# A change to a kernel

A Trainium2 kernel in raw Bass. Each change is traced through the code before it is run; then its result is given, and at the end why.

## The inputs

From the reference program:

~~~python
D_MODEL = 1024
BATCH = 1
SEQ = 256
DEPTH = 2
N_MIXERS = 2
N_A_LAYERS = (DEPTH + 1) // 2
N_B_LAYERS = DEPTH // 2
S5_WIDTH = D_MODEL // 2
S5_GROUP = 16
S5_GROUPS = S5_WIDTH // S5_GROUP
S5_STATE = 64
DT_MIN = 0.001
DT_MAX = 0.1
SB_HEAD_DIM = 64
SB_HEADS = D_MODEL // SB_HEAD_DIM
Q_BLOCK = 128
D_FF = 7 * D_MODEL // 2
N_EXPERTS = 8
TOP_K = 2
NORM_EPS = 1e-6
kernel_name = "hybrid_s5_stickbreaking_moe_sandwich_adaln"
_drawn_inputs = setup_inputs
def setup_inputs(seed: int = 0) -> dict:
    key = jax.random.key(seed)
    ks = jax.random.split(key, 24)
    f32 = jnp.float32
    def nrm(k, shape, std):
        return std * jax.random.normal(k, shape, f32)
    d, w, g, p, hh = D_MODEL, S5_WIDTH, S5_GROUPS, S5_STATE, S5_GROUP
    return {
        "x": nrm(ks[0], (BATCH, SEQ, d), 1.0),
        "c": nrm(ks[1], (BATCH, d), 1.0),
        "ada_w": nrm(ks[2], (DEPTH, d, 6 * d), d ** -0.5),
        "ada_b": nrm(ks[3], (DEPTH, 6 * d), 0.02),
        "norm_g": 1.0 + nrm(ks[4], (DEPTH, 4, d), 0.02),
        "s5_w_in": nrm(ks[5], (N_A_LAYERS, d, w), d ** -0.5),
        "s5_lambda_re": -0.5 + nrm(ks[6], (N_A_LAYERS, g, p), 0.01),
        "s5_lambda_im": math.pi * jnp.arange(p, dtype=f32) + nrm(ks[7], (N_A_LAYERS, g, p), 0.01),
        "s5_b_re": nrm(ks[8], (N_A_LAYERS, g, p, hh), (2.0 * hh) ** -0.5),
        "s5_b_im": nrm(ks[9], (N_A_LAYERS, g, p, hh), (2.0 * hh) ** -0.5),
        "s5_c_re": nrm(ks[10], (N_A_LAYERS, g, hh, p), 0.5 ** 0.5),
        "s5_c_im": nrm(ks[11], (N_A_LAYERS, g, hh, p), 0.5 ** 0.5),
        "s5_d": nrm(ks[12], (N_A_LAYERS, g, hh), 1.0),
        "s5_log_step": jax.random.uniform(ks[13], (N_A_LAYERS, g), f32,
                                          math.log(DT_MIN), math.log(DT_MAX)),
        "s5_w_out": nrm(ks[14], (N_A_LAYERS, w, 2 * d), w ** -0.5),
        "sb_w_qkv": nrm(ks[15], (N_B_LAYERS, d, 3 * d), d ** -0.5),
        "sb_w_out": nrm(ks[16], (N_B_LAYERS, d, d), d ** -0.5),
        "ffn_w_gate_up": nrm(ks[17], (N_A_LAYERS, d, 2 * D_FF), d ** -0.5),
        "ffn_w_down": nrm(ks[18], (N_A_LAYERS, D_FF, d), D_FF ** -0.5),
        "moe_w_router": nrm(ks[19], (N_B_LAYERS, d, N_EXPERTS), d ** -0.5),
        "moe_b_router": nrm(ks[20], (N_B_LAYERS, N_EXPERTS), 0.01),
        "moe_w_gate_up": nrm(ks[21], (N_B_LAYERS, N_EXPERTS, d, 2 * D_FF), d ** -0.5),
        "moe_w_down": nrm(ks[22], (N_B_LAYERS, N_EXPERTS, D_FF, d), D_FF ** -0.5),
    }
def setup_inputs(seed=0):
    import zlib
    import numpy as np
    out = dict(_drawn_inputs(seed))
    spreads = {}
    factors = {}
    for name, (base, spread) in spreads.items():
        noise = np.random.default_rng([zlib.crc32(name.encode()), seed]).standard_normal(out[name].shape)
        drawn = base * np.exp(spread * noise) if base else spread * noise
        out[name] = __import__('jax').numpy.asarray(drawn.astype(out[name].dtype))
    for name, factor in factors.items():
        out[name] = (out[name] * factor).astype(out[name].dtype)
    return out
~~~

## The kernel

This version passes the check below. Parts that the changes do not touch are left out, as marked.

~~~python
import math
from contextlib import ExitStack
import concourse.bass as bass
from concourse import mybir
F32 = mybir.dt.float32
F32R = mybir.dt.float32r
I32 = mybir.dt.int32
U32 = mybir.dt.uint32
ALU = mybir.AluOpType
ACT = mybir.ActivationFunctionType
AX = mybir.AxisListType
P = 128
D = 1024
KD = D // P
# ... lines 15 to 17 left out
NBLK = W5 // P
HG = 16
NS = 64
TPB = 4
NT = NBLK * TPB
# ... lines 23 to 26 left out
NE = 8
# ... lines 28 to 37 left out
G_BANK, U_BANK, T_BANK, S_BANK, Y_BANK = 0, 1, 2, 3, 4
# ... lines 39 to 73 left out
    return N_MOE + {2: 3, 3: 4, 4: 2}.get(g, g)
def pair_turn(p, what, f):
    return p * (PER_PAIR // RING) + pair_place(what, f) // RING
# ... lines 77 to 89 stand in the diff
            return ctx.enter_context(nc.sbuf_tensor(name, shape, dt))
        def sem(name):
            return ctx.enter_context(nc.semaphore(name))
        ps = ctx.enter_context(nc.psum_tensor("ps", [P, 8, 512], F32))
        x_sb = sb("x_sb", [P, TT, D])
        hn = sb("hn", [P, TT, D])
        ident = sb("ident", [P, P])
        ones = sb("ones", [P, P])
        tri = sb("tri", [P, 2 * P])
        incl, strict = tri[:, 0:P], tri[:, P:2 * P]
# ... lines 100 to 113 stand in the diff
        with ExitStack() as first:
            ring, hT, gg, junk, tbuf, arena = (first.enter_context(nc.sbuf_tensor(name, shape, F32)) for name, shape in (
                ("ring", [P, RING, GRAN]), ("hT", [P, KD, SEQ]), ("gg", [P, D]), ("junk", [P, D]), ("tbuf", [P, D]),
                ("arena", [P, ARENA])))
        with ExitStack() as second:
            def sb2(name, shape):
                return second.enter_context(nc.sbuf_tensor(name, shape, F32))
# ... lines 121 to 125 left out
        with ExitStack() as third:
            def sb3(name, shape):
                return third.enter_context(nc.sbuf_tensor(name, shape, F32))
# ... lines 129 to 137 left out
        def view(at, shape):
            n = math.prod(shape)
            names = [f"d{i}" for i in range(len(shape))]
            ap = arena[:, at:at + n]
            if len(shape) == 1:
                return ap
            return ap.rearrange(f"p ({' '.join(names)}) -> p {' '.join(names)}",
                                **{k: v for k, v in zip(names, shape)})
        class Place:
            def __init__(self):
                self.at = 0
            def __call__(self, *shape):
                v = view(self.at, shape)
# ... lines 151 to 154 left out
        resp = pl(2, NT, CHUNK + 1, 32)
        toep = pl(TPB, NBLK, P)
        at_u = pl.at
        uT = pl(NT, NC)
        cosT, sinT, magT = pl(NT, NC), pl(NT, NC), pl(NT, NC)
# ... lines 160 to 167 stand in the diff
        yT = hT[:, 0:NBLK, :]
        u_raw = hn[:, 0, :].rearrange("p (b j c) -> p b j c", b=NBLK, j=CHUNK)
        yg = cosT
        lags = tbuf[:, 0:896].rearrange("p (b k h) -> p b k h", b=NBLK, k=2 * CHUNK - 1)
        skips = tbuf[:, 896:1024].rearrange("p (b h) -> p b h", b=NBLK)
        same = rows[:, 512:544]
# ... lines 174 to 177 left out
        silu_ff = junk[:, :].rearrange("p (c n) -> p c n", c=2)
# ... lines 179 to 205 left out
        sg2 = c32[:, :, :].rearrange("p a b -> p (a b)")
# ... lines 207 to 211 left out
        scT2 = gw_flat[:, 0:SEQ]
        g2 = gw_flat[:, SEQ:SEQ + TT * W2].rearrange("p (t n) -> p t n", n=W2)
        gw2 = ysb_flat[:, 0:TT * 3 * P].rearrange("p (t n) -> p t n", n=3 * P)
# ... lines 215 to 224 stand in the diff
        part_out, mod_ps, mod_out, mod_done = sem("part_out"), sem("mod_ps"), sem("mod_out"), sem("mod_done")
        ss_done, rs_done, ry_done, xn_done, hT_ps, hT_act, hT_dve = (
            sem("ss_done"), sem("rs_done"), sem("ry_done"), sem("xn_done"), sem("hT_ps"), sem("hT_act"), sem("hT_dve"))
        x_new, ys_done, yw_done, diag_done, gg_ps = sem("x_new"), sem("ys_done"), sem("yw_done"), sem("diag_done"), sem("gg_ps")
# ... lines 229 to 236 stand in the diff
            sem("v_ps"), sem("rot_done"), sem("resp_dve"), sem("state_done"), sem("resp_done"), sem("toep_ps"),
            sem("toep_done"), sem("y5_ps"))
        gelu_done, wo_ps, sig_done, glu_done = sem("gelu_done"), sem("wo_ps"), sem("sig_done"), sem("glu_done")
        gate1_done, up1_done = sem("gate1_done"), sem("up1_done")
        silu_done, act_done, tr_done, aT_done = sem("silu_done"), sem("act_done"), sem("tr_done"), sem("aT_done")
        whi_done, wlo_done, xhi_done, xlo_done, ahi_done = (
            sem("whi_done"), sem("wlo_done"), sem("xhi_done"), sem("xlo_done"), sem("ahi_done"))
        qk_done, v_out, zsize_done = sem("qk_done"), sem("v_out"), sem("zsize_done")
        q_xhi, q_xlo, q_whi, q_wlo, q_half, plain_done = (
            sem("q_xhi"), sem("q_xlo"), sem("q_whi"), sem("q_wlo"), sem("q_half"), sem("plain_done"))
        z_ps, exp_done, ln_done, sp_done, spm_done = (
            sem("z_ps"), sem("exp_done"), sem("ln_done"), sem("sp_done"), sem("spm_done"))
        sfx_ps, wexp_done, w_done, o_ps, o_done = (
            sem("sfx_ps"), sem("wexp_done"), sem("w_done"), sem("o_ps"), sem("o_done"))
        lg_ps, lmax_done, pexp_done, sel_done, rank_ps, route_done = (
            sem("lg_ps"), sem("lmax_done"), sem("pexp_done"), sem("sel_done"), sem("rank_ps"), sem("route_done"))
        weighted_done, xe_dve = sem("weighted_done"), sem("xe_dve")
        pick_done, onehot_done, xe_ps, xe_act, st_ps, st_done = (
            sem("pick_done"), sem("onehot_done"), sem("xe_ps"), sem("xe_act"), sem("st_ps"), sem("st_done"))
        ysb_act, ysb_dve, sc_ps, sc_done = sem("ysb_act"), sem("ysb_dve"), sem("sc_ps"), sem("sc_done")
        m_silu, m_act, m_tr, m_aT = sem("m_silu"), sem("m_act"), sem("m_tr"), sem("m_aT")
        t_gate, t_up, t_down, t_silu, t_act, t_tr, t_aT = (
            sem("t_gate"), sem("t_up"), sem("t_down"), sem("t_silu"), sem("t_act"), sem("t_tr"), sem("t_aT"))
        h0_read, a3_done = sem("h0_read"), sem("a3_done")
        tables_done, first_x, first_ps = sem("tables_done"), sem("first_x"), sem("first_ps")
        xe1_ps, xe1_done = sem("xe1_ps"), sem("xe1_done")
        pick2_done, onehot2_done, xe2_ps, xe2_scaled, xe2_done = (
# ... lines 264 to 281 stand in the diff
        MODS_OF = ((0, 0), (0, 6), (1, 0), (1, 6))
        def pcol(i):
            return par[:, i, :]
# ... lines 285 to 290 left out
        def g_cols(s, post):
            return cols[:, C_G:C_G + 64].rearrange("p (k r) -> p k r", r=8)[:, :, 2 * s + post]
# ... lines 293 to 304 left out
        def turned(s, k):
            dst, src = hT[:, k, :], ps[:, Y_BANK + k // 2, 256 * (k % 2):256 * (k % 2) + 256]
# ... lines 307 to 387 left out
        def _(sp):
            def load(n, dst, src, turn=None):
                turn = n // RING if turn is None else turn
                above(sp, used[n % RING], turn)
                sp.dma_start(dst, src).then_inc(landed[n % RING], 16)
            def cols512(w, at):
                return w[:, at:at + 512].rearrange("(k p) n -> p k n", p=P)
# ... lines 395 to 401 stand in the diff
                load_ada(0, r)
            wait_landed(sp, ada_place(0, 2))
            load(N_WIN, gran8(N_WIN), cols512(s5_w_in[0], 0))
            for r in range(4, 8):
                load_ada(0, r)
            for h in range(2):
                load(WOUT_PLACES[h], gran4(WOUT_PLACES[h]),
                     s5_w_out[0][:, D * h:D * h + D].rearrange("(k p) n -> p k n", p=P))
            for r in range(8, MODS):
                load_ada(0, r)
            load(ff_place(0), gran8(ff_place(0)), cols512(ffn_w_gate_up[0], 0))
# ... lines 413 to 445 left out
            sp.wait_ge(route_done, 1)
# ... lines 447 to 463 left out
            for tt in range(TT):
                sp.wait_ge(x_new, 7 + tt)
                sp.dma_start(out[0][P * tt:P * tt + P, :], x_sb[:, tt, :]).then_inc(out_written, 16)
            sp.wait_ge(out_written, 16 * TT)
        @block.gpsimd
        def _(pool):
            count = [0]
            def link(ins):
                count[0] += 1
                ins.then_inc(pool_step, 1)
                pool.wait_ge(pool_step, count[0])
            link(pool.memset(ones[:, :], 1.0))
            pool.affine_select(out=ident[:, :], in_=ones[:, :], compare_op=ALU.is_equal, fill=0.0, base=0,
                               pattern=[[-1, P]], channel_multiplier=1).then_inc(consts_done, 1)
            pool.affine_select(out=incl[:, :], in_=ones[:, :], compare_op=ALU.is_ge, fill=0.0, base=0,
                               pattern=[[-1, P]], channel_multiplier=1).then_inc(consts_done, 1)
            pool.affine_select(out=strict[:, :], in_=ones[:, :], compare_op=ALU.is_gt, fill=0.0, base=0,
                               pattern=[[1, P]], channel_multiplier=-1).then_inc(consts_done, 1)
# ... lines 482 to 484 left out
            pool.affine_select(out=pairs[:, :], in_=pairs[:, :], compare_op=ALU.is_ge, fill=0.0, base=63,
                               pattern=[[64, 2]], channel_multiplier=-1).then_inc(consts_done, 1)
            pool.iota(steps[:, :], [[1, SEQ]], base=0, channel_multiplier=0,
                      allow_small_or_imprecise_dtypes=True).then_inc(consts_done, 1)
            link(pool.memset(half[:, :], -0.5))
            pool.wait_ge(consts_done, 5)
# ... lines 491 to 496 left out
            def mod_bias(layer, lo, hi, subs):
                pool.wait_ge(mod_out, (MODS * layer + hi) // 2)
                m = modc[:, layer, lo:hi, :]
                ins = pool.tensor_tensor(m, m, adab[:, :, MODS * layer + lo:MODS * layer + hi].rearrange("p j r -> p r j"),
# ... lines 501 to 503 left out
                    return
                link(ins)
                for s in subs:
# ... lines 507 to 513 stand in the diff
                link(pool.tensor_tensor(lane_sum, lane_sum, ident[:, 64:64 + NE], ALU.add))
                pool.tensor_tensor(lane_sum, lane_sum, ident[:, 96:96 + NE], ALU.add).then_inc(tables_done, 1)
            def expert_tables():
                pool.memset(scT, 0.0).then_inc(st_done, 1)
# ... lines 518 to 520 left out
                for i, w in enumerate((32, 64)):
                    pool.tensor_copy(slots[:, i, 0:P].rearrange("p (g s) -> p g s", s=w),
                                     steps[:, 0:w].unsqueeze(1).to_broadcast([P, P // w, w])).then_inc(tables_done, 1)
                pool.tensor_copy(slots[:, 2, 0:P], steps[:, 0:P]).then_inc(tables_done, 1)
                pool.tensor_copy(slots[:, 2, P:].rearrange("p (g s) -> p g s", s=32),
# ... lines 526 to 533 stand in the diff
            mod_bias(0, 4, 6, ())
            for s in range(4):
                if s:
                    inverse_norm(s, ss_done, rs_done, 0, 8)
# ... lines 538 to 548 left out
                if s == 2:
                    router_lanes()
                if s == 0:
# ... lines 552 to 572 stand in the diff
                    if s == 0:
                        act.wait_ge(x_in, 16)
                    else:
# ... lines 576 to 578 left out
            def hT_evict(s, parts=(0, 1, 4, 5)):
                act.wait_ge(mod_done, s + 1)
                for k in parts:
                    act.wait_ge(hT_ps, 4 * s + k // 2 + 1)
                    dst, src = turned(s, k)
                    act.activation(dst, src, ACT.Identity, bias=shift_col(s, k), scale=scale_c[:, s, k:k + 1]
# ... lines 585 to 597 left out
            def ada_part(i):
                for r in (0, 1):
                    wait_used(act, ada_place(i // 6, 2 * (i % 6) + r))
                act.activation(part(i), ps[:, ada_bank(i), :], ACT.Copy).then_inc(part_out, 1)
# ... lines 602 to 606 left out
            def wv_out(lo, hi):
                for m in range(lo, hi):
                    i, q = divmod(m, TPB)
                    act.wait_ge(bt_ps, m + 1)
                    act.activation(wv[:, i, TPB * q:TPB * q + TPB, :].rearrange("p t n -> p (t n)"), ps[:, 2 + m % 2, :],
                                   ACT.Copy).then_inc(wv_done, 1)
# ... lines 613 to 619 left out
            def u_out(h):
                act.wait_ge(up_ps, h + 1)
                act.wait_ge(bs_done, 2)
# ... lines 623 to 632 left out
            def y_out(h):
                act.wait_ge(yp_ps, h + 1)
                act.activation(yT[:, 2 * h:2 * h + 2, :].rearrange("p b (c j) -> p b j c", j=CHUNK),
                               ps[:, 4 + h, :].rearrange("p (b j c) -> p b j c", b=2, j=CHUNK), ACT.Copy
                               ).then_inc(gelu_done, 1)
            def w_round(g, half):
                if g < PER_EXPERT:
                    wait_landed(act, ff_place(g))
                    if g >= 2:
# ... lines 642 to 661 stand in the diff
            ada_mod(1)
            wv_out(0, 4)
            hT_evict(0)
# ... lines 665 to 667 left out
            act.activation(sinT, sinT, ACT.Sin, scale=SIN_SCALE).then_inc(table_done, 1)
            act.activation(cosT, cosT, ACT.Sin, scale=SIN_SCALE).then_inc(table_done, 1)
            act.wait_ge(blank_done, 2)
            act.wait_ge(ct_done, 8)
            for i in range(2):
                for g in range(2):
                    r = slice(NS * g, NS * g + NS)
                    act.activation(resp[r, i, :, 0, HG * g:HG * g + HG], cT[r, i], ACT.Copy).then_inc(resp_done, 1)
# ... lines 676 to 679 left out
            act.activation(lags[:, :, CHUNK - 1:, :].rearrange("p b k h -> p b (k h)"),
                           ps[:, 3, :].rearrange("p (b n) -> p b n", b=NBLK), ACT.Copy).then_inc(lags_done, 1)
# ... lines 682 to 713 left out
            def a_round(q, ch):
                act.wait_ge(tr_done, q + 1)
                act.activation(aT_hi[:, ch, :, :].rearrange("p k n -> p (k n)").bitcast(F32R),
                               ps[:, T_BANK if ch else U_BANK, :], ACT.Copy).then_inc(ahi_done, 1)
# ... lines 718 to 758 left out
            def q_x(half):
                k = slice(4 * half, 4 * half + 4)
                act.activation(x_hi[:, k, :].bitcast(F32R), hT[:, k, :], ACT.Copy).then_inc(q_xhi, 1)
            def q_round(h):
# ... lines 763 to 769 left out
                act.activation(half_q(h).bitcast(F32R), ff_half(gran(N_QKV + n), half), ACT.Copy).then_inc(q_whi, 1)
# ... lines 771 to 775 left out
            def qk_out(r):
                wait_used(act, N_QKV + r)
                base = 0 if r % 2 else Y_BANK
                act.activation((qT if r < 2 else kT)[:, 4 * (r % 2):4 * (r % 2) + 4, :], ps[:, base:base + 4, 0:256],
                               ACT.Copy, scale=-DH ** -0.5 if r < 2 else 1.0).then_inc(qk_done, 1)
# ... lines 781 to 786 left out
            for h in range(HEADS // 2 + 1):
                b = h % 2
                if h < HEADS // 2:
# ... lines 790 to 794 left out
                    act.activation(z_e[:, b], z_e[:, b], ACT.Exp, scale=-1.0).then_inc(exp_done, 1)
# ... lines 796 to 816 left out
            def gathered_out(e, skipped=False):
                act.wait_ge(xe_ps, 3 * e + 1)
                for k in range(KD // 2):
                    ins = act.activation(xe[:, k, :], ps[:, G_BANK, P * k:P * k + P], ACT.Identity,
                                         bias=shift_col(3, k), scale=scale_c[:, 3, k:k + 1])
# ... lines 822 to 825 left out
                for k in range(KD):
                    ins = act.activation(xt[:, k, :], ps[:, S_BANK, TAIL * k:TAIL * k + TAIL], ACT.Identity,
                                         bias=shift_col(3, k), scale=scale_c[:, 3, k:k + 1])
                ins.then_inc(xe_act, 1)
            for k in range(KD):
                act.wait_ge(xe_ps, k // 3 + 1)
                act.activation(xe[:, k, :], gathered_first(k)[:, 0:P], ACT.Identity, bias=shift_col(3, k),
                               scale=scale_c[:, 3, k:k + 1]).then_inc(first_x, 1)
            for k in range(KD):
                ins = act.activation(xt[:, k, :], gathered_first(k)[:, P:P + TAIL], ACT.Identity, bias=shift_col(3, k),
                                     scale=scale_c[:, 3, k:k + 1])
# ... lines 837 to 856 left out
            def next_out(e, skipped):
                act.wait_ge(xe_ps, 3 * e + 3)
                for k in range(3):
                    ins = act.activation(xe[:, k, :], gathered(k)[:, 0:P], ACT.Identity, bias=shift_col(3, k),
                                         scale=scale_c[:, 3, k:k + 1])
# ... lines 862 to 867 left out
                    ins = act.activation(xt[:, k, :], gathered(k)[:, P:P + TAIL], ACT.Identity, bias=shift_col(3, k),
                                         scale=scale_c[:, 3, k:k + 1])
# ... lines 870 to 877 left out
            def turned_second(p, b, width):
                act.wait_ge(n_tr, p * FB + b + 1)
                dst, src = turned2(T_BANK, aT2, width)
# ... lines 881 to 952 left out
            def pair_light(p):
# ... lines 954 to 960 left out
                for f in range(FB):
# ... lines 962 to 964 left out
                    dst, src = turned2(G_BANK, aT[:, 0], W2)
# ... lines 966 to 984 left out
            with act.Else():
                with nc.Fori(0, NE, engines=[act.engine], hint_back_edge=True) as e:
# ... lines 987 to 993 left out
                    def narrow(passes):
# ... lines 995 to 1013 left out
                        def turned_item(f, ch, width):
# ... lines 1015 to 1019 left out
                            src = ps[:, T_BANK, 0:4 * width].rearrange("p (c r n) -> p r c n", r=shares, n=width)
# ... lines 1021 to 1030 left out
                    def whole(tail):
                        plain = [] if tail else [gate_at(f) for f in range(FB)]
                        def w_round(h):
# ... lines 1034 to 1037 left out
                            if h >= 3:
                                before, part = divmod(h - 3, 2)
# ... lines 1040 to 1066 left out
                        for half in range(2):
                            act.wait_ge(xe_act, 2 * e + 2)
                            act.wait_ge(xe_dve, e + 1)
                            act.activation(x3_hi[:, 4 * half:4 * half + 4, :].bitcast(F32R), xe[:, 4 * half:4 * half + 4, :],
                                           ACT.Copy).then_inc(xhi_done, 1)
# ... lines 1072 to 1094 left out
        def _(dve):
            count = [0]
            def link(ins):
                count[0] += 1
                ins.then_inc(dve_step, 1)
                dve.wait_ge(dve_step, count[0])
# ... lines 1101 to 1124 left out
            def hT_evict(s):
                dve.wait_ge(mod_done, s + 1)
                for k in (2, 3, 6, 7):
                    dve.wait_ge(hT_ps, 4 * s + k // 2 + 1)
                    dst, src = turned(s, k)
# ... lines 1130 to 1145 left out
            def gate_copy(s):
                dve.wait_ge(gg_ps, s + 1)
                src = ps[:, 0:4:3, :] if s == 1 else ps[:, 6:8, :] if s == 0 else ps[:, 2:4, :] if s == 2 else ps[:, 0:2, :]
                dve.tensor_copy(gg[:, :].rearrange("p (a b) -> p a b", a=2), src).then_inc(gg_done, 1)
                dve.wait_ge(gg_done, s + 1)
# ... lines 1151 to 1168 left out
            def angles():
# ... lines 1170 to 1185 left out
                stt(magT, steps[:, 0:NC].unsqueeze(1).to_broadcast([P, NT, NC]), 0.0,
                    pcol(MAG4).unsqueeze(2).to_broadcast([P, NT, NC]), ALU.is_gt, ALU.mult).then_inc(dve_step, 1)
# ... lines 1188 to 1193 left out
            def complex_blocks(dst, done, powers, terms, ops):
                for i in range(2):
                    a, b = terms[i]
                    step(dve.tensor_tensor(wide(junk), by_power(powers[0]), by_channel(a), ALU.mult))
                    link(dve.tensor_tensor(wide(tbuf), by_power(powers[1]), by_channel(b), ALU.mult))
                    for g in range(2):
                        r = slice(NS * g, NS * g + NS)
                        ins = dve.tensor_tensor(dst(i)[r, :, :, HG * g:HG * g + HG], wide(junk)[r], wide(tbuf)[r], ops[i])
                        if g == 0:
                            step(ins)
                        else:
# ... lines 1205 to 1220 stand in the diff
            p1 = 6.28125
            p2 = 0.0019350051879882812
            p3 = TWO_PI - p1 - p2
# ... lines 1224 to 1257 left out
            def times(dst, src, n, by):
                (dr, di), (sr, si) = ((par[:, i:i + n, :] for i in pair) for pair in (dst, src))
                br, bi = (pcol(i).unsqueeze(1).to_broadcast([P, n, NT]) for i in by)
# ... lines 1261 to 1264 left out
                link(dve.tensor_tensor(dr, si, br, ALU.mult))
                link(dve.tensor_tensor(di, di, dr, ALU.add))
                link(dve.tensor_tensor(dr, ta, tb, ALU.subtract))
# ... lines 1268 to 1273 stand in the diff
            angles()
            dve.wait_ge(blank_done, 2)
            dve.wait_ge(ct_done, 8)
            complex_blocks(lambda i: resp[:, i, :, 1:CHUNK + 1, :], resp_dve, (LR, LI),
                           ((cT[:, 0], cT[:, 1]), (cT[:, 1], cT[:, 0])), (ALU.add, ALU.subtract))
            dve.memset(lags[:, :, 0:CHUNK - 1, :], 0.0).then_inc(resp_dve, 1)
            dve.wait_ge(ct_done, 4)
            dve.tensor_tensor(skips, same.unsqueeze(1).to_broadcast([P, NBLK, 32]),
                              cols[:, C_D:C_D + NBLK].unsqueeze(2).to_broadcast([P, NBLK, 32]), ALU.mult
# ... lines 1283 to 1324 left out
            for i in range(4):
                tt, n = divmod(i, 2)
                dve.wait_ge(sig_done, i + 1)
                dve.tensor_tensor(hn[:, tt, 512 * n:512 * n + 512], ps[:, 2 * i, :],
                                  junk[:, 512 * (i % 2):512 * (i % 2) + 512], ALU.mult).then_inc(glu_done, 1)
# ... lines 1330 to 1838 left out
                add_scattered(NE, 2 * tt + 1)
                dve.wait_ge(sc_done, 4 * NE + 6 + 2 * tt)
                scaled_y(tt, macc[:, tt, :])
# ... lines 1842 to 1862 stand in the diff
                    for n in places:
                        wait_landed(pe, n)
                    above(pe, mod_out, i - 1)
                for k in range(lo, hi):
                    for j in range(4):
                        r, part_k = divmod(j, 2)
                        ins = pe.matmul(ps[32 * j:32 * j + 32, ada_bank(i), :], c32[:, 4 * part_k + k, :],
                                        gran8(places[r])[:, 4 * part_k + k, :], start=k == 0, stop=k == 3,
                                        tile_position=(0, 32 * j))
# ... lines 1872 to 1879 left out
            def transpose_x(s):
                for tt in range(TT):
                    pe.wait_ge(xn_done, 2 * s + tt + 1)
                    for k in range(KD):
                        ins = pe.transpose(ps[:, Y_BANK + k // 2, 256 * (k % 2) + P * tt:256 * (k % 2) + P * tt + P],
                                           hn[:, tt, P * k:P * k + P], ident[:, :])
# ... lines 1886 to 1890 left out
            def gate_row(s):
                pe.wait_ge(diag_done, s + 1)
                for n in range(2):
# ... lines 1894 to 1907 stand in the diff
            ada(1)
            ada_fold(1)
            pe.wait_ge(ct_done, 8)
            for m in range(8):
                i, q = divmod(m, TPB)
                pe.wait_ge(bs_done, i + 1)
                above(pe, wv_done, m - 1)
                for t in range(TPB):
                    ins = pe.transpose(ps[:, 2 + m % 2, P * t:P * t + P],
                                       bs[:, i, TPB * q + t, :, :].rearrange("p d h -> p (d h)"), ident[:, :])
                ins.then_inc(bt_ps, 1)
# ... lines 1919 to 1927 left out
            for h in range(2):
                pe.wait_ge(ur_done, h + 1)
                dst = ps[:, 6 + h, :].rearrange("p (b t c) -> p b t c", b=2, t=TPB)
                for t in range(TPB):
                    for d in range(CHUNK):
                        ins = pe.matmul(dst[32 * d:32 * d + 32, :, t, :], ident[:, 32 * t:32 * t + 32],
                                        u_raw[:, 2 * h:2 * h + 2, CHUNK - 1 - d, :], start=True, stop=True,
                                        tile_position=(0, 32 * d))
                ins.then_inc(up_ps, 1)
            def chunk_sums(h):
                pe.wait_ge(u_done, h + 1)
                if h == 0:
                    pe.wait_ge(wv_done, 8)
# ... lines 1941 to 1979 left out
            def output_rows(h):
                pe.wait_ge(yg_done, h + 1)
                dst = ps[:, 4 + h, :].rearrange("p (b j c) -> p b j c", b=2, j=CHUNK)
                src = yg[:, 8 * h:8 * h + 8, :].rearrange("p (b t) c -> p b t c", b=2)
# ... lines 1984 to 2003 left out
            for i in range(4):
# ... lines 2005 to 2007 left out
                if i == 3:
                    pe.wait_ge(gg_done, 1)
# ... lines 2010 to 2317 left out
            def shared(dst, x, weights, width):
                shares, cols = P // width, 4 * width
                for k in range(KD):
                    for r in range(shares):
                        ins = pe.matmul(dst[width * r:width * r + width, 0:cols], x[:, k, 0:width],
                                        weights[:, k, cols * r:cols * r + cols], start=k == 0, stop=k == KD - 1,
                                        tile_position=(0, width * r))
# ... lines 2325 to 2530 left out
            with pe.Else():
                pe.wait_ge(xe_act, 2)
                scatter(0, 1)
                with nc.Fori(0, NE, engines=[pe.engine], hint_back_edge=True) as e:
# ... lines 2535 to 2543 left out
                    def narrow(passes):
# ... lines 2545 to 2557 left out
                        def product(bank, ch, weights, width):
                            shares = P // width
                            cols = 4 * width
# ... lines 2561 to 2631 left out
                    def whole(tail):
# ... lines 2633 to 2711 left out
                        def turn_tail(f):
                            pe.wait_ge(t_act, tails + f + 1)
                            pe.transpose(ps[:, S_BANK, TAIL_T:TAIL_T + P], at_sb, ident[:, :]).then_inc(t_tr, 1)
# ... lines 2715 to 2737 left out
                            if g == down_at(FB - 2):
                                turn_main(FB - 1)
                                gather(e + 1, True)
# ... lines 2741 to 2755 stand in the diff
        args.append(nc.dram_tensor(f"in_{name}_dram", a.shape, mybir.dt.from_np(a.dtype), kind="ExternalInput").ap())
    args.append(nc.dram_tensor("out_dram", (1, SEQ, D), F32, kind="ExternalOutput").ap())
    program(nc, *args)
    r = run_bass_kernel_spmd(nc, [arrays], core_ids=[0])
    return r.results[0]["out_dram"]
~~~

## The check

Each version is built for the chip and then run in the instruction-level simulator with its race detector on. The run must end, and the outputs must be finite and agree with the reference within bounds. A version can fail by a data race, a semaphore race, a deadlock, NaN or inf, wrong values, a read of memory that it has not written, or a refusal by the build. The simulator fills memory that was never written with NaN and refuses most reads of bytes that still belong to an earlier tile.

## Change 1, to the kernel above

~~~diff
--- before.py
+++ after.py
@@ -77,13 +77,16 @@
 CHUNK = 4
 NC = SEQ // CHUNK
 assert PER_EXPERT % RING == 0
+C_C, C_LRE, C_LIM, C_LS, C_D, C_G = 0, 8, 24, 40, 56, 60
+C_ADAB = 124
+C_ROUTER = C_ADAB + 96
+COLUMNS = C_ROUTER + KD * NE
 def ada_place(layer, r):
     return ADA_PLACES[layer][r]
 def ff_place(g):
     return N_FFN + g if g else N_FFN0
-def program(nc, x, c, ada_w, ada_b, norm_g, s5_w_in, s5_lambda_re, s5_lambda_im, s5_b_re, s5_b_im,
-            s5_c_re, s5_c_im, s5_d, s5_log_step, s5_w_out, sb_w_qkv, sb_w_out, ffn_w_gate_up,
-            ffn_w_down, moe_w_router, moe_b_router, moe_w_gate_up, moe_w_down, out):
+def program(nc, x, ada_w, s5_w_in, s5_w_out, sb_w_qkv, sb_w_out, ffn_w_gate_up, ffn_w_down, moe_b_router,
+            moe_w_gate_up, moe_w_down, columns, s5_cb, out):
     ctx = ExitStack()
     with ctx:
         def sb(name, shape, dt=F32):
@@ -100,14 +103,15 @@
         pairs = sb("pairs", [P, 2])
         steps = sb("steps", [P, SEQ])
         half = sb("half", [P, 1])
-        cols = sb("cols", [P, 128])
+        small = sb("small", [P, COLUMNS])
+        cols = small[:, 0:C_ADAB]
+        adab = small[:, C_ADAB:C_ROUTER].rearrange("p (j r) -> p j r", j=4)
+        wr_sb = small[:, C_ROUTER:COLUMNS].rearrange("p (k n) -> p k n", k=KD)
         c32 = sb("c32", [P, KD, 32])
-        adab = sb("adab", [P, 4, 24])
         modc = sb("modc", [P, 2, MODS, 4])
         scale_c = sb("scale_c", [P, 4, KD])
         gate_c = sb("gate_c", [P, 4, KD])
         stat = sb("stat", [P, 16])
-        wr_sb = sb("wr_sb", [P, KD, NE])
         br_sb = sb("br_sb", [1, NE])
         cnt_i = sb("cnt_i", [1, 5, NE], I32)
         turn_i = sb("turn_i", [1, NE + 2], I32)
@@ -160,8 +164,7 @@
         par = pl(42, NT)
         cT = pl(2, NT, HG)
         rows = pl(640)
-        c_raw = view(at_u, (2, NBLK, NS))
-        b_raw = view(at_u + 2 * NBLK * NS, (2, NT, HG))
+        b_raw = view(at_u, (2, NT, HG))
         bs = ring[:, RING - 2, :].rearrange("p (i t d h) -> p i t d h", i=2, t=NT, d=CHUNK)
         wv = ring[:, RING - 1, :].rearrange("p (i t n) -> p i t n", i=2, t=NT)
         state = [hn[:, i, :].rearrange("p (t c) -> p t c", t=NT) for i in range(2)]
@@ -215,10 +218,9 @@
         ysb4 = ysb_flat.rearrange("p (a n) -> p a n", n=512)
         landed = [sem(f"landed{i}") for i in range(RING)]
         used = [sem(f"used{i}") for i in range(RING)]
-        params_in, x_in, router_in = sem("params_in"), sem("x_in"), sem("router_in")
+        params_in, cb_in, x_in, router_in = sem("params_in"), sem("cb_in"), sem("x_in"), sem("router_in")
         out_written, consts_done = sem("out_written"), sem("consts_done")
-        cols_ready, cols_ps, cols_done, silu_c_done, gg_done = (
-            sem("cols_ready"), sem("cols_ps"), sem("cols_done"), sem("silu_c_done"), sem("gg_done"))
+        c32_done, silu_c_done, gg_done = sem("c32_done"), sem("silu_c_done"), sem("gg_done")
         dve_step = sem("dve_step")
         pool_step = sem("pool_step")
         gate_in = sem("gate_in")
@@ -229,8 +231,7 @@
         u_ps, u_done = sem("u_ps"), sem("u_done")
         turn_ready, trig1_done = sem("turn_ready"), sem("trig1_done")
         angle_done, table_done, blank_done = sem("angle_done"), sem("table_done"), sem("blank_done")
-        ct_ps, ct_done, bs_done, bt_ps, wv_done = (
-            sem("ct_ps"), sem("ct_done"), sem("bs_done"), sem("bt_ps"), sem("wv_done"))
+        ct_done, bs_done, bt_ps, wv_done = sem("ct_done"), sem("bs_done"), sem("bt_ps"), sem("wv_done")
         ur_done, up_ps, yg_done, yp_ps = sem("ur_done"), sem("up_ps"), sem("yg_done"), sem("yp_ps")
         lags_ps, lags_done = sem("lags_ps"), sem("lags_done")
         v_ps, rot_done, resp_dve, state_done, resp_done, toep_ps, toep_done, y5_ps = (
@@ -264,18 +265,10 @@
             sem("pick2_done"), sem("onehot2_done"), sem("xe2_ps"), sem("xe2_scaled"), sem("xe2_done"))
         first_act, first_dve, gate3_done = sem("first_act"), sem("first_dve"), sem("gate3_done")
         n_silu, n_act, n_tr, n_aT = sem("n_silu"), sem("n_act"), sem("n_tr"), sem("n_aT")
-        r_c = rows[0:KD, 0:P]
-        r_lam = rows[0:NT, 128:384].rearrange("p (a n) -> p a n", a=2)
-        r_ls = rows[0:NT, 384:386]
-        r_lsb = rows[0:NT, 512:640].rearrange("p (a n) -> p a n", a=2)
-        r_d = junk[0:NBLK, 512:640]
-        r_g = tbuf[0:8, :]
-        r_b = junk[0:24, 0:512]
         def part(i):
             return rows[:, 0:512] if i < 4 else tbuf[:, 512 * (i % 2):512 * (i % 2) + 512]
         def ada_bank(i):
             return 2 if i == 8 else i % 2
-        C_C, C_LRE, C_LIM, C_LS, C_D, C_G = 0, 8, 24, 40, 56, 60
         (STEP, XM, THETA, KTURN, TURN, COST, SIN1, COS1, MAG, DEN, FHI, FLO,
          T0, T1, T2, T3, MAG2, MAG4) = range(18)
         LR, LI, QR, QI, TA, TB = range(18, 42, 4)
@@ -395,7 +388,6 @@
             def load_ada(layer, r):
                 n = ada_place(layer, r)
                 load(n, gran8(n), cols512(ada_w[layer], 512 * r))
-            sp.wait_ge(params_in, 16 * 13)
             for r in range(4):
                 if r >= 2:
                     wait_landed(sp, ada_place(0, r - 2))
@@ -507,7 +499,8 @@
                     link(pool.tensor_scalar(scale_c[:, s, :], mods(s, 1), 1.0, None, ALU.add))
                     pool.tensor_tensor(scale_c[:, s, :], scale_c[:, s, :], g_cols(s, 0), ALU.mult).then_inc(mod_done, 1)
             def router_lanes():
-                pool.wait_ge(router_in, 32)
+                pool.wait_ge(params_in, 16)
+                pool.wait_ge(router_in, 16)
                 link(pool.memset(wr_wide.rearrange("p k n -> p (k n)"), 0.0))
                 pool.tensor_copy(wr_wide[:, :, 0:NE], wr_sb[:, :, :]).then_inc(tables_done, 1)
                 link(pool.tensor_tensor(lane_sum, ident[:, 0:NE], ident[:, 32:32 + NE], ALU.add))
@@ -526,8 +519,8 @@
                                  steps[:, P:P + 32].unsqueeze(1).to_broadcast([P, 4, 32])).then_inc(tables_done, 1)
                 pool.memset(rcol[:, NE, :], -1.0).then_inc(tables_done, 1)
             pool.memset(ring[:, RING - 2, :], 0.0).then_inc(blank_done, 1)
+            pool.memset(resp.rearrange("p i t d h -> p (i t d h)"), 0.0).then_inc(blank_done, 1)
             inverse_norm(0, ss_done, rs_done, 0, 8)
-            pool.memset(resp.rearrange("p i t d h -> p (i t d h)"), 0.0).then_inc(blank_done, 1)
             for i in range(2):
                 pool.memset(stat[:, 2 + i:3 + i], 0.0).then_inc(landed[RING - 2 + i], 16)
             mod_bias(0, 0, 4, (0,))
@@ -552,21 +545,10 @@
                     mod_bias(0, 6, 10, (1,))
         @block.scalar
         def _(act):
-            act.dma_start(r_c, c.rearrange("a (k n) -> (a k) n", n=P)).then_inc(params_in, 16)
-            act.dma_start(r_lam[:, 0, :], s5_lambda_re[0].rearrange("(t g) n -> t (g n)", g=2)).then_inc(params_in, 16)
-            act.dma_start(r_lam[:, 1, :], s5_lambda_im[0].rearrange("(t g) n -> t (g n)", g=2)).then_inc(params_in, 16)
-            act.dma_start(r_ls, s5_log_step[0].rearrange("(t g) -> t g", g=2)).then_inc(params_in, 16)
-            act.dma_start(r_d, s5_d[0].rearrange("(b g) h -> b (g h)", b=NBLK)).then_inc(params_in, 16)
-            act.dma_start(r_g, norm_g.rearrange("a b n -> (a b) n")).then_inc(params_in, 16)
-            act.dma_start(r_b, ada_b.rearrange("l (r n) -> (l r) n", n=512)).then_inc(params_in, 16)
+            act.dma_start(small[:, :], columns).then_inc(params_in, 16)
             act.dma_start(x_sb[:, :, :], x[0].rearrange("(t p) d -> p t d", p=P)).then_inc(x_in, 16)
-            for i, w in enumerate((s5_b_re, s5_b_im)):
-                for g in range(2):
-                    act.dma_start(b_raw[NS * g:NS * g + NS, i], w[0].rearrange("(t g) n h -> g n t h", g=2)[g]
-                                  ).then_inc(params_in, 16)
-            for i, w in enumerate((s5_c_re, s5_c_im)):
-                act.dma_start(c_raw[:, i], w[0].rearrange("(b g) h n -> (g h) b n", b=NBLK)).then_inc(params_in, 16)
-            act.dma_start(wr_sb[:, :, :], moe_w_router[0].rearrange("(k p) n -> p k n", p=P)).then_inc(router_in, 16)
+            act.dma_start(cT.rearrange("p i t h -> p (i t h)"), s5_cb[0]).then_inc(cb_in, 16)
+            act.dma_start(b_raw.rearrange("p i t h -> p (i t h)"), s5_cb[1]).then_inc(cb_in, 16)
             act.dma_start(br_sb[:, :], moe_b_router).then_inc(router_in, 16)
             def pre_stats(s):
                 for tt in range(TT):
@@ -642,20 +624,17 @@
                         wait_used(act, ff_place(g - 2))
                     act.activation(ff_half(w_hi[:, g % 2, :], half).bitcast(F32R), ff_half(gran(ff_place(g)), half),
                                    ACT.Copy).then_inc(whi_done, 1)
+            act.wait_ge(params_in, 16)
+            act.wait_ge(consts_done, 5)
+            act.activation(cols[:, 0:KD], cols[:, 0:KD], ACT.Silu).then_inc(silu_c_done, 1)
             pre_stats(0)
-            act.wait_ge(cols_done, 1)
-            act.activation(cols[:, 0:KD], cols[:, 0:KD], ACT.Silu).then_inc(silu_c_done, 1)
             act.wait_ge(turn_ready, 1)
             act.activation(pcol(SIN1), pcol(TURN), ACT.Sin, scale=SIN_SCALE).then_inc(trig1_done, 1)
             act.activation(pcol(COS1), pcol(COST), ACT.Sin, scale=SIN_SCALE).then_inc(trig1_done, 1)
             for a in range(0, P, 32):
                 act.activation(same[a:a + 32, :], ident[a:a + 32, a:a + 32], ACT.Copy).then_inc(ct_done, 1)
-            act.wait_ge(ct_ps, 1)
-            for i in range(2):
-                c_t = ps[:, 2 + i, :].rearrange("p (t g h) -> p t g h", g=2, h=HG)
-                for g in range(2):
-                    r = slice(NS * g, NS * g + NS)
-                    act.activation(cT[r, i], c_t[r, :, g, :], ACT.Copy, scale=-1.0 if i else 1.0).then_inc(ct_done, 1)
+            act.wait_ge(cb_in, 32)
+            act.activation(cT[:, 1], cT[:, 1], ACT.Copy, scale=-1.0).then_inc(ct_done, 4)
             ada_part(0)
             ada_mod(0)
             ada_part(1)
@@ -1205,16 +1184,12 @@
                             ins.then_inc(done, 1)
                     dve.wait_ge(dve_step, count[0])
                     dve.wait_ge(done, i + 1)
-            dve.wait_ge(params_in, 16 * 13)
-            dve.tensor_copy(r_lsb, r_ls.unsqueeze(2).to_broadcast([NT, 2, NS])).then_inc(cols_ready, 1)
-            dve.wait_ge(cols_ps, 2)
-            link(dve.tensor_copy(cols[:, 0:124], ps[:, 0, 0:124]))
-            dve.tensor_copy(adab[:, :, :], ps[:, 1, 0:96].rearrange("p (a b) -> p a b", a=4)).then_inc(cols_done, 1)
-            dve.wait_ge(cols_done, 1)
+            dve.wait_ge(params_in, 16)
+            dve.wait_ge(consts_done, 5)
             lre, lim, ls = (cols[:, a:a + NT] for a in (C_LRE, C_LIM, C_LS))
             exp_small(pcol(STEP), ls)
             dve.wait_ge(silu_c_done, 1)
-            dve.tensor_copy(c32[:, :, :], cols[:, 0:KD].unsqueeze(2).to_broadcast([P, KD, 32])).then_inc(cols_done, 1)
+            dve.tensor_copy(c32[:, :, :], cols[:, 0:KD].unsqueeze(2).to_broadcast([P, KD, 32])).then_inc(c32_done, 1)
             link(dve.tensor_tensor(pcol(THETA), lim, pcol(STEP), ALU.mult))
             link(dve.tensor_scalar(pcol(KTURN), pcol(THETA), 1 / TWO_PI, MAGIC, ALU.mult, ALU.add))
             link(dve.tensor_scalar(pcol(KTURN), pcol(KTURN), MAGIC, None, ALU.subtract))
@@ -1268,6 +1243,7 @@
             times((LR + 2, LI + 2), (LR, LI), 2, (LR + 1, LI + 1))
             times((QR + 1, QI + 1), (LR, LI), 3, (QR, QI))
             dve.wait_ge(blank_done, 1)
+            dve.wait_ge(cb_in, 32)
             complex_blocks(lambda i: bs[:, i], bs_done, (QR, QI),
                            ((b_raw[:, 0], b_raw[:, 1]), (b_raw[:, 1], b_raw[:, 0])), (ALU.subtract, ALU.add))
             hT_evict(0)
@@ -1842,21 +1818,7 @@
             new_x(3)
         @block.tensor
         def _(pe):
-            def columns(dst, src, n):
-                return pe.transpose(dst, src, ident[0:n, 0:n])
             pe.wait_ge(consts_done, 5)
-            pe.wait_ge(cols_ready, 1)
-            columns(ps[:, 0, C_C:C_C + KD], r_c, KD)
-            columns(ps[:, 0, C_LRE:C_LRE + NT], r_lam[:, 0, :], NT)
-            columns(ps[:, 0, C_LIM:C_LIM + NT], r_lam[:, 1, :], NT)
-            columns(ps[:, 0, C_LS:C_LS + NT], rows[0:NT, 512:640], NT)
-            columns(ps[:, 0, C_D:C_D + NBLK], r_d, NBLK)
-            for k in range(KD):
-                ins = columns(ps[:, 0, C_G + 8 * k:C_G + 8 * k + 8], r_g[:, P * k:P * k + P], 8)
-            ins.then_inc(cols_ps, 1)
-            for j in range(4):
-                ins = columns(ps[:, 1, 24 * j:24 * j + 24], r_b[:, P * j:P * j + P], 24)
-            ins.then_inc(cols_ps, 1)
             def ada(i, lo=0, hi=4):
                 places = [ada_place(i // 6, 2 * (i % 6) + r) for r in (0, 1)]
                 if lo == 0:
@@ -1894,14 +1856,7 @@
                     ins = pe.matmul(ps[:, (6 + n, 3 * n, 2 + n, n)[s], :], ones[:, :], tbuf[:, 512 * n:512 * n + 512],
                                     start=True, stop=True)
                 ins.then_inc(gg_ps, 1)
-            for i in range(2):
-                for b in range(NBLK):
-                    for g in range(2):
-                        ins = pe.matmul(ps[NS * g:NS * g + NS, 2 + i, P * b:P * b + P], c_raw[:, i, b, :], ident[:, :],
-                                        start=True, stop=True, tile_position=(0, NS * g))
-            ins.then_inc(ct_ps, 1)
-            pe.wait_ge(cols_done, 1)
-            pe.wait_ge(cols_done, 2)
+            pe.wait_ge(c32_done, 1)
             ada(0)
             transpose_x(0)
             ada_fold(0)
@@ -2741,15 +2696,30 @@
                     by_kind(whole, narrow)
                     scatter(e + 1)
                 gate_row(3)
-_INS = ["x", "c", "ada_w", "ada_b", "norm_g", "s5_w_in", "s5_lambda_re", "s5_lambda_im", "s5_b_re", "s5_b_im",
-        "s5_c_re", "s5_c_im", "s5_d", "s5_log_step", "s5_w_out", "sb_w_qkv", "sb_w_out", "ffn_w_gate_up",
-        "ffn_w_down", "moe_w_router", "moe_b_router", "moe_w_gate_up", "moe_w_down"]
+_INS = ["x", "ada_w", "s5_w_in", "s5_w_out", "sb_w_qkv", "sb_w_out", "ffn_w_gate_up", "ffn_w_down", "moe_b_router",
+        "moe_w_gate_up", "moe_w_down", "columns", "s5_cb"]
+def laid_out(inputs):
+    import numpy as np
+    def by_state(a):
+        return a.reshape(NT, 2 * NS).T
+    lam = [by_state(inputs[f"s5_lambda_{part}"][0]) for part in ("re", "im")]
+    log_step = by_state(np.repeat(inputs["s5_log_step"][0][:, None], NS, axis=1))
+    skip = inputs["s5_d"][0].reshape(NBLK, P).T
+    gains = inputs["norm_g"].reshape(8, KD, P).transpose(2, 1, 0).reshape(P, 8 * KD)
+    bias = inputs["ada_b"].reshape(24, 4, P).transpose(2, 1, 0).reshape(P, 96)
+    router = inputs["moe_w_router"][0].reshape(KD, P, NE).transpose(1, 0, 2).reshape(P, KD * NE)
+    columns = np.concatenate([inputs["c"].reshape(KD, P).T, *lam, log_step, skip, gains, bias, router], axis=1)
+    c = [inputs[f"s5_c_{part}"][0].reshape(NT, 2, HG, NS).transpose(1, 3, 0, 2) for part in ("re", "im")]
+    b = [inputs[f"s5_b_{part}"][0].reshape(NT, 2, NS, HG).transpose(1, 2, 0, 3) for part in ("re", "im")]
+    s5_cb = np.stack([np.concatenate([w.reshape(P, NT * HG) for w in pair], axis=1) for pair in (c, b)])
+    return {**inputs, "columns": columns, "s5_cb": s5_cb}
 def kernel(**inputs):
     import numpy as np
     import concourse.bacc as bacc
     from concourse.bass_utils import run_bass_kernel_spmd
     nc = bacc.Bacc("TRN2", target_bir_lowering=False, num_devices=1)
     arrays, args = {}, []
+    inputs = laid_out(inputs)
     for name in _INS:
         a = np.ascontiguousarray(inputs[name])
         arrays[f"in_{name}_dram"] = a
~~~

### Trace

1. The hunks in order.
- Constants `C_*` move to module level, with new `C_ADAB`=124, `C_ROUTER`=220, `COLUMNS`=284; `program` takes `columns` and `s5_cb` and loses twelve small inputs.
- `cols`, `adab`, `wr_sb` become slices of one SBUF tensor `small`.
- `c_raw` goes; `b_raw` moves to arena offset `at_u`.
- Semaphores: `cb_in` and `c32_done` are new; `cols_ready`, `cols_ps`, `cols_done`, `ct_ps` go.
- The staging views in `rows`, `junk`, `tbuf` go.
- SP loses its wait on `params_in`.
- `router_lanes` waits `params_in` 16 and `router_in` 16.
- Pool clears `resp` before `inverse_norm(0, ...)`.
- ACT issues five DMAs; Silu moves before `pre_stats(0)`; `cT` is loaded and its half 1 negated.
- DVE loses the PSUM copies and gains waits on `consts_done` and `cb_in`.
- PE loses the parameter transposes and the `c_raw` products (banks 0 to 3).
- The host gains `laid_out`.

2. Space and constants. `KD` is 8 and `NE` is 8, so 220 + 64 = 284. The old three tensors held 128 + 96 + 64 = 288 words per partition, so `small` is 4 words less. `KD` and `NE` stand above the constants, so the names resolve at import.

3. Does the host layout place each value in its old column? The widths are c 8, lambdas 16 + 16, step 16, skip 4, gains 64, bias 96, router 64, sum 284. The starts are 0, 8, 24, 40, 56, 60, 124, 220, which match the constants.
Lambda (32, 64) reshaped to (16, 128) and transposed puts partition g*64+n in column t; the old DMA `(t g) n -> t (g n)` followed by a transpose gave the same. The step repeats each group's value 64 times, as `r_lsb` did. The skip (32, 16) reshaped to (4, 128) equals `b (g h)`.
Gains transpose to (p, k, r), column 60 + 8k + r, which is what `g_cols` views with r=8. Bias (24, 4, 128) becomes (p, j, r); the old transposes wrote column 24j + r, and `adab` splits with j=4. Router becomes (p, k, n). All agree.

4. Does `s5_cb` agree? For C, (32, 16, 64) becomes (16, 2, 16, 64), then transpose(1, 3, 0, 2) gives (g, n, t, h), so partition 64g+n holds c[2t+g, h, n]. The old product put column 128b + 16g' + h into the view `t g h`, whose `[r, :, g, :]` is again c[2t+g, h, n]. For B, (16, 2, 64, 16) by (1, 2, 0, 3) is g, n, t, h, the old `g n t h`. Two halves of 256 concatenate to 512 words, matching `(i t h)`; `np.stack` makes shape (2, 128, 512). The imaginary sign is restored by `scale=-1.0` on `cT[:, 1]`. The thirteen names in `_INS` are in the order of `program`'s arguments, with `out` last.

5. Who orders the first reads of `small`? There is one DMA on `params_in`, 16. The Trainium skill's DMA page says only the full 16 means all bytes landed; ACT and DVE each wait for 16 before touching `cols`. ACT overwrites columns 0 to 7 with Silu and increments `silu_c_done`; DVE reads columns 40 to 55 meanwhile, disjoint, and reads 0 to 7 only after `dve.wait_ge(silu_c_done, 1)`. PE reads `c32` after `c32_done` 1, incremented by the one copy that writes it.
Pool's `mod_bias` reads `adab` after `pool.wait_ge(mod_out, ...)`. Its data come from ada products that PE starts after `c32_done`, and DVE had `params_in` before that copy. The gains read in the same function follow that wait. `router_lanes` waits for `params_in` itself.

6. Does `router_in` 16 suffice? Only `br_sb` now increments it, 16 in all. The printed wait asks 16, so it can be met. The reader of `br_sb` is left out, so its wait cannot be read here.

7. `cb_in`: two DMAs add 16 each and both readers wait for 32, which neither can supply alone. ACT waits before the negation, DVE before `complex_blocks` on `b_raw`. The DVE wait also precedes its read of `cT[:, 0]`.

8. `ct_done`: the four `same` copies bring it to 4, the negation adds 4 for 8. Can 8 arrive without the negation? Only five instructions increment it and the first four total 4, so no. The `resp` copies on ACT, `complex_blocks` on DVE and the transposes on PE all ask 8. An increment above 1 from a compute instruction already occurs: `pool.memset(...).then_inc(landed[RING - 2 + i], 16)`. DVE's wait for 4, guarding `same`, comes after its wait for 8.

9. Does `b_raw` at `at_u` collide with anything? It covers 2*16*16 = 512 words of the 1024 of `uT`, so `cosT` at 1024 onward is untouched. `uT` is filled in `u_out` after `act.wait_ge(bs_done, 2)`; the `bs_done` increments sit on the last instruction of each pass over `b_raw`, with every earlier product linked or waited. The DMAs into `cT` and `b_raw` come at the start, with no printed earlier user of those bytes.

10. Which waits died with the removed blocks? `ident` used to reach ACT through `cols_done`; now `act.wait_ge(consts_done, 5)` stands before the `same` copies. The five increments come from `ident`, `incl`, `strict`, `pairs` and `steps`, so 5 needs them all. DVE's reads of `steps` come after its own wait for 5.
The staging bytes in `rows`, `junk` and `tbuf` lose writers and readers together, so `part(0)` overwriting `rows` has nothing left to outrun.

11. PSUM: banks 0 and 1 first receive ada products now; banks 2 and 3 first receive the `bs` transposes. No evacuation of the removed products remains to collide. Each ada group opens with `start=k == 0`, so no earlier contents are needed.

12. SP without its wait: `load` still goes through `above(sp, used[...], turn)`, and the deleted wait covered only staging buffers outside `ring`. The two ring places holding `bs` and `wv` still get their `landed` credit from Pool after the clears.

13. `blank_done`: the clear of `ring[:, RING - 2, :]` increments first, that of `resp` second, now with nothing between. Could the `resp` clear meet DVE's wait for 1 early? The Trainium skill's GPSIMD page completes an instruction when all eight cores are done; each core takes its instructions in order, so the second cannot complete before the first. The move adds no wait.

14. Is there a cycle? ACT needs `params_in`, `consts_done` and `x_in`, then `turn_ready` from DVE. DVE needs `params_in`, `consts_done` and `silu_c_done`, which ACT gives before `pre_stats`. PE needs `c32_done` from DVE ahead of its ada work. The chain runs one way and ends at DMAs and Pool's constants.

15. Weighing: no fault was met in layout, counts or order. The riskiest new access is the DVE read of `cT` and `b_raw` straight from DMA, closed by `dve.wait_ge(cb_in, 32)` and `dve.wait_ge(ct_done, 8)`. What remains open is left-out code that could still wait for an old count. The forecast is that the version passes.

Verdict before the run: it passes the check (chance of passing: 88 in 100).

### Result

The version passed the check. It also gave the right result on a Trainium2 chip.

## Why change 1 passed

A near version failed with a data race:

~~~text
RaceCondition: Single-core race (core 0)
READ(ident) without proper synchronization with prior op WRITE(ident) which is Pool instruction #7, but this READ is only synchronized with Pool instructions through #4.
Prior Instruction I-1473 :  PL TensorScalarAffineSelect wait:S[pool_step]>=1 out=[dt.float32@ident_set:[[128, 128], [1, 128]]] in=[R[Pool_zero], dt.float32@ones_set:[[128, 128], [1, 128]]] base=0 pattern=[[-1, 128]] channel_multiplier=1 compare_op=AluOpType.is_equal fill_value=nan  update:S[consts_done]++1
[cut]
~~~

From that version to this one:

~~~diff
--- before.py
+++ after.py
@@ -626,4 +626,5 @@
                                    ACT.Copy).then_inc(whi_done, 1)
             act.wait_ge(params_in, 16)
+            act.wait_ge(consts_done, 5)
             act.activation(cols[:, 0:KD], cols[:, 0:KD], ACT.Silu).then_inc(silu_c_done, 1)
             pre_stats(0)
@@ -1185,4 +1186,5 @@
                     dve.wait_ge(done, i + 1)
             dve.wait_ge(params_in, 16)
+            dve.wait_ge(consts_done, 5)
             lre, lim, ls = (cols[:, a:a + NT] for a in (C_LRE, C_LIM, C_LS))
             exp_small(pcol(STEP), ls)
~~~

The weak spot is the order of Pool's constants. The old kernel shows no direct wait on ACT in its printed lines before those reads: PE waited `pe.wait_ge(consts_done, 5)`, transposed, DVE copied after `cols_ps`, and ACT waited `cols_done`. The change deletes that chain, yet ACT still copies `ident[a:a + 32, a:a + 32]` into `same`.

The version keeps it right with `act.wait_ge(consts_done, 5)`, before Silu and so before those copies. The printed increments are five: `ident`, `incl`, `strict`, `pairs` and the iota into `steps`, so 5 needs `ident`.

The near version lacked this wait and the same one on DVE. Its message names an unsynchronized read of `ident` against the `affine_select` that writes it. The reader is not named; likely it is the `same` copies, since PE waits for 5 itself. The rule comes from the message: a read must be ordered after the write it uses, and being ordered only after earlier Pool instructions is not enough. The run does not show which of the two waits was needed, since both lines were added together; each alone is not run.

The new DMA reads hold as well: `cb_in` 32 and `params_in` 16 are full counts, and the Trainium skill's DMA page says only the full count means the data landed.

The trace in hindsight. The forecast was right. Step 10 decided it: it listed the waits lost with the removed blocks and closed `ident` on ACT's new wait, and `ident` is the tensor on which the near version failed. Recounted: 284 columns, 288 words before, thirteen names, five increments of `consts_done`, and 4 + 4 on `ct_done`. Steps 6, 9 and 11 rest partly on left-out lines: the reader of `br_sb`, the write of `uT` in `u_out`, and all users of banks 2 and 3 before the `bs` transposes. The pass settles step 15's open doubt for this run, that left-out code might wait for an old count.

To carry over. When a change removes on-chip work whose semaphores also carried an order to another engine, list each remaining read on that engine and find a wait that still orders it after its writer, constants from Pool included.
